# A change to a kernel

A Trainium2 kernel in Tile for eight cores. Each change is traced through the code before it is run; then its result is given, and at the end why.

## The inputs

From the reference program:

~~~python
D_MODEL = 1024
BATCH = 1
SEQ = 1024
DEPTH = 1
CHUNK = 64
MIX_WIDTH = D_MODEL
CONV_WIDTH = MIX_WIDTH // 2
CONV_KERNEL = 31
HGRN_WIDTH = MIX_WIDTH - CONV_WIDTH
HGRN_HEAD_DIM = 128
HGRN_HEADS = HGRN_WIDTH // HGRN_HEAD_DIM
IN_WIDTH = 2 * CONV_WIDTH + 4 * HGRN_WIDTH
D_FF = -(-8 * D_MODEL // (3 * 256)) * 256
N_MOD = 6
EPS = 1e-6
kernel_name = "hymba_conformer_hgrn2_adaln_block"
_drawn_inputs = setup_float32
def setup_float32(seed: int = 0) -> dict:
    key = jax.random.key(0)
    ks = jax.random.split(key, 20)
    nrm = lambda k, shape, s: jax.random.normal(k, shape, jnp.float32) * s
    gain = lambda k, shape: 1.0 + nrm(k, shape, 0.05)
    return {
        "x": nrm(ks[0], (BATCH, SEQ, D_MODEL), 1.0),
        "c": nrm(ks[1], (BATCH, D_MODEL), 1.0),
        "w_ada": nrm(ks[2], (DEPTH, D_MODEL, N_MOD * D_MODEL), D_MODEL ** -0.5),
        "b_ada": nrm(ks[3], (DEPTH, N_MOD * D_MODEL), 0.02),
        "g_pre_mix": gain(ks[4], (DEPTH, D_MODEL)),
        "g_post_mix": gain(ks[5], (DEPTH, D_MODEL)),
        "w_in": nrm(ks[6], (DEPTH, D_MODEL, IN_WIDTH), D_MODEL ** -0.5),
        "conv_w": nrm(ks[7], (DEPTH, CONV_KERNEL, CONV_WIDTH), CONV_KERNEL ** -0.5),
        "conv_b": nrm(ks[8], (DEPTH, CONV_WIDTH), 0.02),
        "conv_ln_g": gain(ks[9], (DEPTH, CONV_WIDTH)),
        "conv_ln_b": nrm(ks[10], (DEPTH, CONV_WIDTH), 0.02),
        "hgrn_lower_bounds": nrm(ks[11], (DEPTH, HGRN_WIDTH), 0.1),
        "hgrn_norm_g": gain(ks[12], (DEPTH, HGRN_HEAD_DIM)),
        "w_out": nrm(ks[13], (DEPTH, MIX_WIDTH, D_MODEL), MIX_WIDTH ** -0.5),
        "g_pre_ffn": gain(ks[14], (DEPTH, D_MODEL)),
        "g_post_ffn": gain(ks[15], (DEPTH, D_MODEL)),
        "w_ffn_in": nrm(ks[16], (DEPTH, D_MODEL, 2 * D_FF), D_MODEL ** -0.5),
        "w_ffn_out": nrm(ks[17], (DEPTH, D_FF, D_MODEL), D_FF ** -0.5),
    }
def setup_float32(seed=0):
    import zlib
    import numpy as np
    out = dict(_drawn_inputs(seed))
    spreads = {}
    factors = {'conv_b': 6.503, 'conv_ln_g': 2.985, 'conv_ln_b': 8.0, 'hgrn_norm_g': 3.073}
    for name, (base, spread) in spreads.items():
        noise = np.random.default_rng([zlib.crc32(name.encode()), seed]).standard_normal(out[name].shape)
        drawn = base * np.exp(spread * noise) if base else spread * noise
        out[name] = __import__('jax').numpy.asarray(drawn.astype(out[name].dtype))
    for name, factor in factors.items():
        out[name] = (out[name] * factor).astype(out[name].dtype)
    return out
def setup_inputs():
    return {k: jnp.asarray(v).astype(jnp.bfloat16) for k, v in setup_float32(0).items()}
~~~

## The kernel

This version passes the check below. Parts that the changes do not touch are left out, as marked.

~~~python
import concourse.bass as bass
import concourse.tile as tile
from concourse import mybir
from concourse.libnrt import (
    TRN2_NUM_CORES_PER_NODE,
    PhysicalAddress,
    get_dma_mask_from_physical,
    logical_to_physical_core_id,
)
BF = mybir.dt.bfloat16
F32 = mybir.dt.float32
I16 = mybir.dt.int16
AF = mybir.ActivationFunctionType
OP = mybir.AluOpType
ALL = [list(range(8))]
EIGHT = ("core_a", "core_b", "hbm")
EPS = 1e-6
P = 128
NODE = TRN2_NUM_CORES_PER_NODE
HALF = 1408
GROUPS = ((0, 3), (3, 3), (6, 3), (9, 2))
OGROUPS = ((0, 4), (4, 4), (8, 3))
def input_shard_spec():
    return {
        "c": (None, EIGHT),
        "w_ada": (None, EIGHT, None),
        "w_ffn_out": (None, "hbm", None),
    }
def phys_of(node_id_4):
    return [logical_to_physical_core_id(lg, node_id_4, trn_type="TRN2") for lg in range(NODE)]
def kernel(tc, ins, outs):
    nc = tc.nc
    x = ins["x"][0]
    out = outs[0]
    V, S, T, G, SY = nc.vector, nc.scalar, nc.tensor, nc.gpsimd, nc.sync
# ... lines 36 to 39 left out
    same = phys_of(0) == phys_of(1)
    narms = NODE if same else 4 * NODE
    def dep(frm, to):
        tc.add_manual_dep(frm.ins, to.ins.name, mybir.DependencyInfo(mybir.DependencyClass.Sync, mybir.DependencyReason.DATA), reason="")
    ET = mybir.EngineType
    with (
# ... lines 46 to 48 left out
        tc.sbuf_pool(name="act", bufs=1) as act,
        tc.sbuf_pool(name="db", bufs=2) as db,
        tc.psum_pool(name="ps", bufs=8) as psp,
    ):
        def bank(shape, dt=F32, name="bank"):
            return psp.tile(shape, dt, name=name, tag="bank")
        hist = []
        small = []
        FLY = (4, 3)
        def psize(ap):
            n = 1
            for d in ap.shape:
                n *= d
            return max(1, round(2 * n / 262144))
        def load(dst, src, gate=None, fly=0):
            size = psize(dst)
            i = SY.dma_start(out=dst, in_=src)
            k, have = len(hist), 0
            while k > 0 and have < (fly or (FLY[0] if len(hist) < 12 else FLY[1])):
                k -= 1
                have += hist[k][1]
            if k > 0:
                dep(i, hist[k - 1][0])
            if gate is not None:
                dep(i, gate)
            hist.append((i, size))
            if small:
                small.pop(0)()
            return i
        def wtile(src, kk, n, name, gate=None, pieces=2):
            t = wt.tile([P, 8 * 512], BF, name=name, tag="w8")
            v = t[:, 0:kk * n].rearrange("p (k n) -> p k n", k=kk)
            st = (kk + pieces - 1) // pieces
            for a in range(0, kk, st):
                b = min(kk, a + st)
                load(v[:, a:b, :], src[:, a:b, :], gate)
                gate = None
            return v
        class Coll:
            def __init__(self, stream, outs_, n=1):
                self.cm = tc.collective(replica_groups=ALL, shared_outs=outs_, sems=n, stream=stream)
                self.cc = self.cm.__enter__()
            def gather(self, recv, send, pat):
                self.cc.remote_dma_broadcast_einops(recv[:], send[:], remote_sem=self.cc.sems[0], repeat=pat)
                self.cc.wait_inc(self.cc.sems[0], 16, acquire=[recv[:]])
                self.close()
            def close(self):
                self.cm.__exit__(None, None, None)
        mr1 = cst.tile([P, 8, 16], F32, name="mr1")
        mr2 = cst.tile([P, 8, 32], F32, name="mr2")
        br = cst.tile([32, P], F32, name="br")
        Sg = act.tile([P, 8, 512], BF, name="Sg", tag="Sg")
        hp = [act.tile([P, 4, P], BF, name=f"hp{i}") for i in range(2)]
        c_m1 = Coll("m1", [mr1[:]])
        wa = act.tile([P, 2048], BF, name="wa", tag="x2")
        ccol = cst.tile([P, 1], BF, name="ccol")
        mhalf = cst.tile([P, 4], F32, name="mhalf")
        V.memset(mhalf[:], -0.5)
        ce = cst.tile([P, 1], F32, name="ce")
        S.activation(ce[:], mhalf[:, 0:1], AF.Exp)
        S.dma_start(out=ccol[:], in_=ins["c"].rearrange("a (p f) -> p (a f)", f=1), allow_slow_non_contiguous=True)
        S.dma_start(out=wa[:, 0:1024], in_=ins["w_ada"][0][:, 0:1024])
        offs = {}
        def rows(names, t, eng):
            row = 0
            for nm in names:
                n = ins[nm].shape[1] // P
                go = lambda o=t[row:row + n, :], nm=nm: eng.dma_start(out=o, in_=ins[nm][0].rearrange("(r p) -> r p", p=P))
                go() if eng is S else small.append(go)
                offs[nm] = (t, row, n)
                row += n
        prmA = cst.tile([56, P], BF, name="prmA")
        rows(("b_ada", "g_pre_mix"), prmA, S)
        pid_s = SY.partition_id()
        xt = cst.tile([P, 1024], BF, name="xt")
        xh = act.tile([32, 1024], BF, name="xh", tag="res")
        cwr = cst.tile([32, 512], BF, name="cwr")
        V.memset(cwr[:], 0.0)
        SY.dma_start(out=xt[:], in_=x[bass.ds(pid_s * 128, 128), :])
        SY.dma_start(out=xh[:], in_=x[bass.ds(((pid_s + 7) % 8) * 128 + 96, 32), :])
        SY.dma_start(out=wa[:, 1024:2048], in_=ins["w_ada"][0][:, 1024:2048])
        w_f = wt.tile([P, 8, 512], BF, name="w_f", tag="w8")
        load(w_f[:, :, 0:256], w_in[:, :, 1536:1792])
        load(w_f[:, 0:4, 256:512], w_in[:, 0:4, 1792:2048])
        def win(c0, name, pc=1, fly=0):
            t = wt.tile([P, 8, 512], BF, name=name, tag="w8")
            for h in range(2):
                for k in range(0, 8, 8 // pc):
                    load(t[:, k:k + 8 // pc, h * 256:h * 256 + 256], w_in[:, k:k + 8 // pc, c0 + h * 256:c0 + h * 256 + 256], None, fly)
            return t
        prmB = cst.tile([33, P], BF, name="prmB")
        cbr = cst.tile([1, 512], BF, name="cbr")
        ones = cst.tile([P, 512], BF, name="ones")
        one1 = ones[:, 0:P]
        V.memset(one1, 1.0)
        onesf = cst.tile([P, P], F32, name="onesf")
        V.memset(onesf[:], 1.0)
        V.memset(ones[:, P:512], 1.0)
        sc = cst.tile([P, 1], BF, name="sc")
        def warm(n, rhs=None):
            pw = bank([P, 512], F32, "pw")
            for _ in range(n):
                T.matmul(pw[:], lhsT=one1, rhs=ones[:] if rhs is None else rhs, start=True, stop=True)
        pw0 = bank([P, P], F32, "pw")
        for _ in range(4):
            T.matmul(pw0[:], lhsT=one1, rhs=one1, start=True, stop=True)
        warm(10)
        identf = cst.tile([P, P], F32, name="identf")
        G.affine_select(out=identf[:], in_=onesf[:], pattern=[[-1, P]], compare_op=OP.is_equal, fill=0.0, base=0, channel_multiplier=1)
        ident = cst.tile([P, P], BF, name="ident")
        V.tensor_copy(out=ident[:], in_=identf[:])
        hd = cst.tile([32, 4], F32, name="hd")
        V.tensor_reduce(out=hd[:], in_=identf[0:32, 0:32].rearrange("p (a h) -> p h a", a=8), axis=mybir.AxisListType.X, op=OP.add)
        msel = cst.tile([32, 8, 4], F32, name="msel")
        G.affine_select(out=msel[:], in_=hd[:].unsqueeze(1).to_broadcast([32, 8, 4]), pattern=[[-4, 8], [0, 4]], compare_op=OP.is_ge, fill=0.0, base=-4, channel_multiplier=1)
        ptab = cst.tile([32, 8], F32, name="ptab")
        G.affine_select(out=ptab[:], in_=onesf[0:32, 0:8], pattern=[[4, 8]], compare_op=OP.is_gt, fill=0.0, base=0, channel_multiplier=-1)
        rtab = cst.tile([P, 8, 8], F32, name="rtab")
        G.affine_select(out=rtab[:], in_=onesf[:, 0:64].rearrange("p (a b) -> p a b", a=8), pattern=[[1, 8], [-1, 8]], compare_op=OP.is_gt, fill=0.0, base=0, channel_multiplier=0)
        G.dma_start(out=cwr[0:31, :], in_=ins["conv_w"][0])
        m32 = cst.tile([P, 32], BF, name="m32")
        with nc.allow_low_precision("0/1 mask"):
            V.tensor_reduce(out=m32[:], in_=identf[:].rearrange("p (r c) -> p c r", r=4), axis=mybir.AxisListType.X, op=OP.add)
        ST = act.tile([P, 4, P], BF, name="ST")
        V.memset(ST[:], 0.0)
        m16 = cst.tile([P, P], I16, name="m16")
        m8 = cst.tile([P, P], I16, name="m8")
        mB = cst.tile([P, P], I16, name="mB")
        def pair_mask(m, lv):
            v = m[:].rearrange("p (n e) -> p n e", e=2 * lv)
            n = 64 // lv
            G.memset(m[:], 0)
            G.memset(v[:, :, lv:2 * lv], 1)
            G.affine_select(out=v, in_=v, pattern=[[-2 * lv, n], [0, 2 * lv]], compare_op=OP.is_ge, fill=0.0, base=0, channel_multiplier=1)
            G.affine_select(out=v, in_=v, pattern=[[2 * lv, n], [0, 2 * lv]], compare_op=OP.is_ge, fill=0.0, base=lv - 1, channel_multiplier=-1)
        def base_mask(m):
            v = m[:].rearrange("p (n e) -> p n e", e=8)
            G.memset(m[:], 1)
            G.affine_select(out=v, in_=v, pattern=[[-8, 16], [0, 8]], compare_op=OP.is_ge, fill=0.0, base=0, channel_multiplier=1)
            G.affine_select(out=v, in_=v, pattern=[[8, 16], [1, 8]], compare_op=OP.is_ge, fill=0.0, base=0, channel_multiplier=-1)
# ... lines 189 to 191 left out
        for lv in (64, 32, 16, 8):
            kL[lv] = act.tile([P, 4, P], BF, name=f"k{lv}")
            qL[lv] = act.tile([P, 4, P], BF, name=f"q{lv}")
# ... lines 195 to 198 left out
        def rstd_rows(ssq, n, scale, name, np_=P):
            v = cst.tile([P, n], F32, name=name + "_v")
            V.tensor_scalar(v[0:np_, :], ssq, scale, EPS, OP.mult, OP.add)
            r = cst.tile([P, n], F32, name=name + "_r")
            G.tensor_tensor(r[0:np_, :], v[0:np_, :], mhalf[0:np_, 0:n], OP.pow)
            rsv[name] = v
            return r[0:np_, :]
        S.activation(ce[:], ccol[:], AF.Exp, scale=-1.0)
        spw = cst.tile([P, 1], F32, name="spw")
        S.activation(spw[:], mhalf[:, 0:1], AF.Softplus)
        cr = cst.tile([P, 1], F32, name="cr")
        V.tensor_scalar(cr[:], ce[:], 1.0, None, OP.add)
        cr2 = cst.tile([P, 1], F32, name="cr2")
        V.reciprocal(cr2[:], cr[:])
        V.tensor_tensor(sc[:], ccol[:], cr2[:], OP.mult)
        pid_v = V.partition_id()
        msel2 = cst.tile([32, 32], F32, name="msel2")
        V.tensor_scalar(msel2[:], msel[:].rearrange("p a b -> p (a b)"), ptab[:, bass.ds(pid_v, 1)], None, OP.mult)
        rsel = cst.tile([P, 8], F32, name="rsel")
        V.tensor_copy(out=rsel[:], in_=rtab[:].rearrange("p a b -> p (a b)")[:, bass.ds(pid_v * 8, 8)])
        junkh = act.tile([32, 1024], BF, name="junkh", tag="hh")
        ssh = cst.tile([32, 1], F32, name="ssh")
        V.scalar_tensor_tensor(junkh[:], xh[:], 1.0, xh[:], OP.mult, OP.mult, accum_out=ssh[:])
        junk = act.tile([P, 1024], BF, name="junk", tag="junk")
        ssx = cst.tile([P, 1], F32, name="ssx")
# ... lines 224 to 226 left out
        def pcol(nm):
            t, o, n = offs[nm]
            return prmT[t.name][:, o:o + n]
        def ptrans(t, n, name):
            r = cst.tile([P, n], F32, name=name)
            pp = bank([P, n], BF, "pp")
            T.transpose(pp[:], t[:], ident[0:n, 0:n])
            prmT[t.name] = r
            return pp, r
        def pcopy(pp, r):
            return V.tensor_copy(out=r[:], in_=pp[:])
        modc = cst.tile([P, 48], F32, name="modc")
        def mod_mm(w, n):
            pm = bank([P, n], F32, "pm")
            for j in range(n):
                T.matmul(pm[:, j:j + 1], lhsT=w[:, j * P:(j + 1) * P], rhs=sc[:], start=True, stop=True)
            return pm
        def mod_send(pm, n, coll, recv):
            send = cst.tile([P, n], F32, name=f"ms{n}")
            V.tensor_copy(out=send[:], in_=pm[:])
            coll.gather(recv, send, "R p f -> S p R f")
        def mod_recv(recv, j0, n):
            mt = cst.tile([P, n], F32, name=f"mt{n}")
            V.tensor_reduce(out=mt[:], in_=recv[:].rearrange("p r j -> p j r"), axis=mybir.AxisListType.X, op=OP.add)
            V.tensor_tensor(modc[:, j0:j0 + n], mt[:], pcol("b_ada")[:, j0:j0 + n], OP.add)
        pm_1 = mod_mm(wa, 16)
        mod_send(pm_1, 16, c_m1, mr1)
        gz = cst.tile([P, 4], F32, name="gz")
# ... lines 255 to 258 left out
        cwT = cst.tile([P, 4, 32], BF, name="cwT")
# ... lines 260 to 263 left out
        wU = cst.tile([P, 4, 4, 8], BF, name="wU")
# ... lines 265 to 271 left out
        dgu = [cst.tile([P, 4, 8, 32], BF, name=f"dgu{b}") for b in range(4)]
        def diag(b, eng):
            eng.tensor_tensor(dgu[b][:], wU[:, :, b, :].unsqueeze(3).to_broadcast([P, 4, 8, 32]), m32[:].unsqueeze(1).unsqueeze(1).to_broadcast([P, 4, 8, 32]), OP.mult)
# ... lines 275 to 290 left out
        xn = act.tile([P, 1024], BF, name="xn", tag="xn")
        V.tensor_scalar(xn[:], xt[:], rx, None, OP.mult)
        xhn = act.tile([32, 1024], BF, name="xhn", tag="ef")
        S.activation(xhn[:], xh[:], AF.Copy, scale=rh)
        mod_recv(mr1, 0, 16)
        A1 = cst.tile([P, 8], F32, name="A1")
# ... lines 297 to 305 left out
        hTs = [act.tile([P, 4, 160], BF, name=f"hT{i}", tag=f"hT{i}") for i in range(2)]
        def hTk(k):
            return hTs[k // 4][:, k % 4, :]
        KORD = (4, 5, 0, 6, 1, 7, 2, 3)
# ... lines 310 to 315 left out
        hh = act.tile([P, 8, 32], F32, name="hh", tag="hh")
# ... lines 317 to 319 left out
        def zT(w, name, z=None, bs_=range(4)):
            z = bank([P, 4, P], F32, name) if z is None else z
            for b in bs_:
                for i, k in enumerate(KORD):
                    T.matmul(z[:, b, :], lhsT=w[:, k, b * P:(b + 1) * P], rhs=hTk(k)[:, 32:160], start=(i == 0), stop=(i == 7))
            return z
        def D(shape, name, tag="D"):
            return db.tile(shape, F32, name=name, tag=tag)
# ... lines 328 to 331 left out
        srst = cst.tile([P, 4, P], BF, name="srst")
        V.memset(srst[:], 1.0)
        V.memset(srst[:, :, 0:1], 0.0)
        u = act.tile([P, 4, 162], BF, name="u")
        V.memset(u[:, :, 160:162], 0.0)
        zc = act.tile([P, 512], F32, name="zc", tag="zc")
        V.tensor_scalar(zc[:], zf[:].rearrange("p h t -> p (h t)"), -20.0, None, OP.max)
        L = act.tile([P, 512], F32, name="L", tag="L")
        S.activation(L[:], zc[:], AF.Softplus, scale=-1.0)
        ce2 = cst.tile([P, 1], F32, name="ce2")
        S.activation(ce2[:], L[:, 0:1], AF.Exp)
        nb = act.tile([P, 4, P], F32, name="nb", tag="nb")
        zk = act.tile([P, 512], F32, name="zk", tag="junk")
        G.tensor_tensor(zk[:], zc[:], L[:], OP.add)
        V.tensor_tensor_scan(nb[:].rearrange("p h t -> p (h t)"), srst[:].rearrange("p h t -> p (h t)"), L[:], 0.0, OP.mult, OP.add)
        nbe = cst.tile([P, 4], F32, name="nbe")
        V.tensor_copy(out=nbe[:], in_=nb[:, :, 127])
        De = D([P, 4, P], "De")
        V.tensor_tensor(De[:], nb[:], nb[:, :, 127:128].to_broadcast([P, 4, P]), OP.subtract)
        kT = act.tile([P, 4, P], BF, name="kT")
        S.activation(kT[:].rearrange("p h t -> p (h t)"), zk[:], AF.Exp, scale=-1.0)
        Ee = db.tile([P, 4, P], BF, name="Ee", tag="E")
        S.activation(Ee[:], De[:], AF.Exp)
        EL = {}
        def level(lv, eng, tag):
            nbl = 64 // lv
            Dl = D([P, 4 * nbl, 2, lv], "Dl" + tag, tag)
            v4 = nb[:].rearrange("p h (b e s) -> p (h b) e s", e=2, s=lv)
            ref = v4[:, :, 0, lv - 1:lv].to_broadcast([P, 4 * nbl, lv])
            eng.tensor_tensor(Dl[:, :, 0, :], v4[:, :, 0, :], ref, OP.subtract)
            eng.tensor_tensor(Dl[:, :, 1, :], ref, v4[:, :, 1, :], OP.subtract)
            EL[lv] = Dl
        def level_exp(lv):
            E = act.tile([P, 4, P], BF, name=f"E{lv}")
            S.activation(E[:].rearrange("p h t -> p (h t)"), EL[lv][:].rearrange("p a b c -> p (a b c)"), AF.Exp)
            EL[lv] = E
        def half_of(t, lv, e):
            return t[:].rearrange("p h (b e s) -> p (h b) e s", e=2, s=lv)[:, :, e, :]
        def klev(lv, eng):
            eng.tensor_tensor(half_of(kL[lv], lv, 0), half_of(kT, lv, 0), half_of(EL[lv], lv, 0), OP.mult)
        level(64, V, "D")
        kt = act.tile([P, 4, P], BF, name="kt")
# ... lines 374 to 376 left out
        DB = act.tile([P, 64, 8], F32, name="DB", tag="ddG")
# ... lines 378 to 385 left out
        for i in range(2):
            t = db.tile([P, 2, 160], F32, name="tg", tag="cg")
# ... lines 388 to 391 left out
        bs = cst.tile([4, P], F32, name="bs")
        V.tensor_copy(out=bs[:], in_=pe_[:])
# ... lines 394 to 401 left out
        vt = act.tile([P, 512], BF, name="vt")
# ... lines 403 to 405 left out
        Eq = act.tile([P, 4, P], BF, name="Eq")
        S.activation(Eq[:], nb[:], AF.Exp, scale=-1.0)
        EBk = db.tile([P, 4, P], BF, name="EBk", tag="E")
        S.activation(EBk[:].rearrange("p h t -> p (h t)"), DB[:].rearrange("p a b -> p (a b)"), AF.Exp)
        EBq = act.tile([P, 4, P], BF, name="EBq")
# ... lines 411 to 414 left out
        ktok = act.tile([P, 4, P], BF, name="ktok")
        V.tensor_copy(out=ktok[:], in_=pkt[:])
        zv = [bank([P, 2, 160], F32, "zv") for _ in range(2)]
        def zv_block(b):
            for k in KORD:
                T.matmul(zv[b // 2][:, b % 2, :], lhsT=w_v[:, k, b * P:(b + 1) * P], rhs=hTk(k), start=(k == KORD[0]), stop=(k == KORD[7]))
# ... lines 421 to 424 left out
        Ss = act.tile([P, 512], BF, name="Ss")
        V.tensor_copy(out=Ss[:], in_=pS[:])
# ... lines 427 to 435 left out
        C0 = cst.tile([P, 32], F32, name="C0")
# ... lines 437 to 444 left out
        C = cst.tile([P, 8, 4], F32, name="C")
        UA = [act.tile([P, 2, 2, 156], BF, name=f"UA{i}") for i in range(2)]
        UD = [act.tile([P, 2, 2, 156], BF, name=f"UD{i}") for i in range(2)]
        def shift(i):
            pus = []
            for r in range(4):
                pus.append(bank([P, 2, 156], F32, "pus"))
            for e in range(2):
                for r in range(4):
                    for q in range(4):
                        T.matmul(pus[r][32 * q:32 * q + 32, e, :], lhsT=ident[32 * r:32 * r + 32, 32 * r:32 * r + 32], rhs=u[32 * r:32 * r + 32, 2 * i + e, 2 + q:158 + q], start=True, stop=True)
            return pus
        def shift_evac(i, pus, eng):
            for r in range(2):
                if eng is S:
                    S.activation(UA[i][:, r, :, :], pus[r][:], AF.Copy)
                else:
                    V.tensor_copy(out=UD[i][:, r, :, :], in_=pus[2 + r][:])
        pu0 = shift(0)
        shift_evac(0, pu0, V)
        shift_evac(0, pu0, S)
        V.tensor_tensor(C[:], C0[:].rearrange("p (a b) -> p a b", a=8), rsel[:].unsqueeze(2).to_broadcast([P, 8, 4]), OP.mult)
        zq = zT(w_q, "zq", None, (0, 1))
        pu1 = shift(1)
# ... lines 469 to 472 left out
        kB = act.tile([P, 4, P], BF, name="kB")
        V.tensor_tensor(kB[:], kT[:], EBk[:], OP.mult)
        py = bank([P, 4, P], F32, "py")
        def conv(b):
            T.matmul(py[:, b, :], lhsT=cbr[:, b * P:(b + 1) * P], rhs=ones[0:1, 0:P], start=True, stop=False)
            for j in range(8):
                for r in range(4):
                    src = UA[b // 2][:, r, b % 2, :] if r < 2 else UD[b // 2][:, r - 2, b % 2, :]
                    T.matmul(py[32 * r:32 * r + 32, b, :], lhsT=dgu[b][:, r, j, :], rhs=src[:, 4 * j:4 * j + 128], start=False, stop=(j == 7))
        zT(w_q, "zq", zq, (2, 3))
        conv(0)
# ... lines 484 to 486 left out
        SgP = act.tile([P, 7, 2, P], BF, name="SgP", tag="x2")
        SgD = act.tile([P, 7, P], BF, name="SgD", tag="xn")
        SgA = act.tile([P, 7, P], BF, name="SgA", tag="junk")
        def sgp(h):
            G.tensor_tensor(SgP[:, :, h, :], Sg[:, 0:7, (2 + h) * P:(3 + h) * P], C[:, 0:7, 2 + h:3 + h].to_broadcast([P, 7, P]), OP.mult)
        def sga(rs):
            for r in rs:
                S.activation(SgA[:, r, :], Sg[:, r, P:2 * P], AF.Copy, scale=C[:, r, 1:2])
        def Sgr(r, h):
            return SgD[:, r, :] if h == 0 else SgA[:, r, :] if h == 1 else SgP[:, r, h - 2, :]
        sgp(0)
        sgp(1)
        qT = act.tile([P, 4, P], BF, name="qT")
        S.activation(qT[:], zq[:], AF.Silu)
        sga(range(4))
        def qmul(lv):
            V.tensor_tensor(half_of(qL[lv], lv, 1), half_of(qT, lv, 1), half_of(EL[lv], lv, 1), OP.mult)
        for lv in (64, 32, 16, 8):
            qmul(lv)
        qB = act.tile([P, 4, P], BF, name="qB")
        V.tensor_tensor(qB[:], qT[:], EBq[:], OP.mult)
        qt = act.tile([P, 4, P], BF, name="qt")
        V.tensor_tensor(qt[:], qT[:], Eq[:], OP.mult)
        for r in range(7):
            V.tensor_scalar(SgD[:, r, :], Sg[:, r, 0:P], C[:, r, 0:1], None, OP.mult)
        yb = act.tile([P, 4, P], BF, name="yb", tag="yb")
        S.activation(yb[:], py[:], AF.Copy)
        sga(range(4, 7))
        mu = act.tile([P, P], BF, name="mu")
        yc = act.tile([P, 4, P], BF, name="yc")
        y2 = act.tile([P, 4, P], BF, name="y2", tag="y2")
        def ln_sums():
            pmu = bank([P, P], F32, "pmu")
            for b in range(4):
                T.matmul(pmu[:], lhsT=one1, rhs=yb[:, b, :], start=(b == 0), stop=(b == 3))
            V.tensor_scalar(mu[:], pmu[:], 1.0 / 512, None, OP.mult)
            V.tensor_tensor(yc[:], yb[:], mu[:].unsqueeze(1).to_broadcast([P, 4, P]), OP.subtract)
            V.tensor_tensor(y2[:], yc[:], yc[:], OP.mult)
        def ln_var():
            pv = bank([P, 1], F32, "pv")
            for b in range(4):
                T.matmul(pv[:], lhsT=y2[:, b, :], rhs=one1[:, 0:1], start=(b == 0), stop=(b == 3))
            return rstd_rows(pv[:], 1, 1.0 / 512, "rv")
        def row_diag(g_post, gate0, name):
            col = cst.tile([P, 8], F32, name=name + "c")
            V.tensor_tensor(col[:], modc[:, gate0:gate0 + 8], pcol(g_post), OP.mult)
            dd = act.tile([P, 8, P], BF, name="dd" + name, tag="ddG")
            G.affine_select(out=dd[:], in_=col[:].unsqueeze(2).to_broadcast([P, 8, P]), pattern=[[0, 8], [-1, P]], compare_op=OP.is_equal, fill=0.0, base=0, channel_multiplier=1)
            return dd
        def row_mm(dd):
            pb2 = [bank([P, 512], F32, "pb") for _ in range(2)]
            for hf in range(2):
                T.matmul(pb2[hf][:], lhsT=one1, rhs=dd[:, 4 * hf:4 * hf + 4, :].rearrange("p a b -> p (a b)"), start=True, stop=True)
            return pb2
        def row_bcast(dd, name):
            r = cst.tile([P, 1024], BF, name=name, tag=name)
            for hf in range(2):
                pb = bank([P, 512], F32, "pb")
                T.matmul(pb[:], lhsT=one1, rhs=dd[:, 4 * hf:4 * hf + 4, :].rearrange("p a b -> p (a b)"), start=True, stop=True)
                S.activation(r[:, hf * 512:hf * 512 + 512], pb[:], AF.Copy)
            return r
        def score(kk, qq):
            psB = bank([P, 4, P], F32, "psB")
            for h in range(4):
                T.matmul(psB[:, h, :], lhsT=kk[:, h, :], rhs=qq[:, h, :], start=True, stop=True)
            return psB
        def pred(m, psB):
            V.copy_predicated(ST[:], m[:].unsqueeze(1).to_broadcast([P, 4, P]), psB[:])
        psx16 = score(kL[16], qL[16])
        psx8 = score(kL[8], qL[8])
        ln_sums()
        psA = bank([P, 4, P], F32, "psA")
        for h in range(4):
            T.matmul(psA[0:64, h, 64:128], lhsT=kL[64][:, h, 0:64], rhs=qL[64][:, h, 64:128], start=True, stop=True)
            for b in range(2):
                o = 64 * b
                T.matmul(psA[o:o + 32, h, o + 32:o + 64], lhsT=kL[32][:, h, o:o + 32], rhs=qL[32][:, h, o + 32:o + 64], start=True, stop=True)
        S.activation(ST[0:64, :, 64:128], psA[0:64, :, 64:128], AF.Copy)
        S.activation(ST[0:32, :, 32:64], psA[0:32, :, 32:64], AF.Copy)
        S.activation(ST[64:96, :, 96:128], psA[64:96, :, 96:128], AF.Copy)
        psxB = score(kB, qB)
        rv = ln_var()
        pm_2 = mod_mm(wa2.rearrange("p k n -> p (k n)"), 32)
        pred(m16, psx16)
        mod_send(pm_2, 32, c_m2, mr2)
        c_h2 = Coll("h2", [hp[i][:] for i in range(2)], 2)
        ddv = act.tile([P, P], F32, name="ddv", tag="dd")
        V.tensor_scalar(ddv[:], identf[:], rv[:, 0:1], None, OP.mult)
        zo = bank([P, 4, P], F32, "zo")
        def zo_blocks(bs_):
            for b in bs_:
                for i, k in enumerate(KORD):
                    T.matmul(zo[:, b, :], lhsT=w_og[:, k, b * P:(b + 1) * P], rhs=hTk(k)[:, 32:160], start=(i == 0), stop=(i == 7))
        zo_blocks((0, 1))
        pr = bank([P, P], F32, "pr")
        T.matmul(pr[:], lhsT=onesf[:], rhs=ddv[:], start=True, stop=True)
        pred(m8, psx8)
        yn = act.tile([P, 4, P], F32, name="yn", tag="ef")
        V.tensor_tensor(yn[:], yc[:], pr[:].unsqueeze(1).to_broadcast([P, 4, P]), OP.mult)
        mixA = act.tile([P, 4, P], BF, name="mixA")
        mixB = act.tile([P, 4, P], BF, name="mixB")
        lg, lb = pcol("conv_ln_g"), pcol("conv_ln_b")
        for b in range(4):
            S.activation(mixA[:, b, :], yn[:, b, :], AF.Silu, scale=lg[:, b:b + 1], bias=lb[:, b:b + 1])
        pred(mB, psxB)
        po = bank([P, 4, P], F32, "po")
        for h in (0, 2, 1, 3):
            for r in range(7):
                T.matmul(po[:, h, :], lhsT=Sgr(r, h), rhs=qt[:, h, :], start=(r == 0 and h == 0), stop=False)
        for h in range(4):
            T.matmul(po[:, h, :], lhsT=vt[:, h * P:(h + 1) * P], rhs=ST[:, h, :], start=False, stop=(h == 3))
        mod_recv(mr2, 16, 32)
        ddG1 = row_diag("g_post_mix", 16, "G1")
        A2 = cst.tile([P, 8], F32, name="A2")
        V.scalar_tensor_tensor(A2[:], modc[:, 32:40], 1.0, pcol("g_pre_ffn"), OP.add, OP.mult)
        sh2 = modc[:, 24:32]
        osq = act.tile([P, 4, P], BF, name="osq")
        S.activation(osq[:], po[:], AF.Square)
        PIECES = ((0, 512), (512, 256), (768, 256))
        pm = [bank([P, n], F32, f"pm{i}") for i, (_, n) in enumerate(PIECES)]
        def wo_mm(i, ks):
            c0, n = PIECES[i]
            w = (w_o0, w_o1, w_o1)[i]
            for k in ks:
                mx = mixA if k < 4 else mixB
                T.matmul(pm[i][:], lhsT=mx[:, k % 4, :], rhs=w[:, k, c0 % 512:c0 % 512 + n], start=(k == 0), stop=(k == 7))
        zo_blocks((2, 3))
        pos = bank([P, 4], F32, "pos")
        for h in range(4):
            T.matmul(pos[:, h:h + 1], lhsT=osq[:, h, :], rhs=one1[:, 0:1], start=True, stop=True)
        ro = rstd_rows(pos[:], 4, 1.0 / 128, "ro")
        sg = act.tile([P, 4, P], F32, name="sg", tag="zc")
        S.activation(sg[:], zo[:], AF.Silu)
        G1 = row_bcast(ddG1, "G1")
        S.activation(spw[:], ssx[:], AF.Sqrt)
        ng = pcol("hgrn_norm_g")
        og = act.tile([P, 4, P], F32, name="og", tag="L")
        V.scalar_tensor_tensor(og[:], po[:], ng, sg[:], OP.mult, OP.mult)
        ddo = act.tile([P, 4, P], BF, name="ddo", tag="dd")
        for i in range(4):
            V.tensor_scalar(ddo[:, i, :], ident[:], ro[:, i:i + 1], None, OP.mult)
        wo_mm(0, range(4))
        wo_mm(1, range(4))
        pro = [bank([P, 2, P], F32, "pro") for _ in range(2)]
        for i in range(2):
            T.matmul(pro[i][:], lhsT=one1, rhs=ddo[:, 2 * i:2 * i + 2, :], start=True, stop=True)
            V.tensor_tensor(mixB[:, 2 * i:2 * i + 2, :], og[:, 2 * i:2 * i + 2, :], pro[i][:], OP.mult)
        wo_mm(2, range(4))
        ddG2 = row_diag("g_post_ffn", 40, "G2")
        def accum(acc, ss, i, scale, first, name):
            v = cst.tile([P, 1], F32, name=f"{name}{i}")
            if acc is None and first is None:
                V.tensor_scalar(v[:], ss[:, i:i + 1], scale, None, OP.mult)
            else:
                V.tensor_scalar(v[:], ss[:, i:i + 1], scale, first if acc is None else acc[:], OP.mult, OP.add)
            return v
        def rsqrt(ss, acc, name):
            d = cst.tile([P, 1], F32, name=name + "d")
            S.activation(d[:], ss, AF.Sqrt, scale=1.0 / 1024, bias=acc[:])
            r = cst.tile([P, 1], F32, name=name)
            V.reciprocal(r[:], d[:])
            return r[:]
        ss2 = cst.tile([P, 3], F32, name="ss2")
        sy = cst.tile([P, 3], F32, name="sy")
        sxy = cst.tile([P, 3], F32, name="sxy")
        junkd = act.tile([P, 512], BF, name="junkd", tag="y2")
        junk = act.tile([P, 1024], BF, name="junk_", tag="junk")
        x2 = act.tile([P, 1024], F32, name="x2", tag="x2")
        psl = [slice(c0, c0 + n) for c0, n in PIECES]
        yg = act.tile([P, 1024], F32, name="yg", tag="Sg")
        def gated(i):
            V.tensor_tensor(yg[:, psl[i]], pm[i][:], G1[:, psl[i]], OP.mult)
        def cross(i):
            V.scalar_tensor_tensor(junkd[:, 0:PIECES[i][1]], yg[:, psl[i]], 2.0, xt[:, psl[i]], OP.mult, OP.mult, accum_out=sxy[:, i:i + 1])
        def sqy(i):
            S.activation(junk[:, psl[i]], yg[:, psl[i]], AF.Square, accum_out=sy[:, i:i + 1])
        def sqm(i):
            S.activation(junk[:, psl[i]], pm[i][:], AF.Square, accum_out=ss2[:, i:i + 1])
        def resid(i):
            V.scalar_tensor_tensor(x2[:, psl[i]], yg[:, psl[i]], rm, xt[:, psl[i]], OP.mult, OP.add)
        epsc = cst.tile([P, 1], F32, name="epsc")
        G.memset(epsc[:], EPS)
        xb = act.tile([P, 1024], BF, name="xb", tag="ef")
        xa = [act.tile([P, 4, 132], BF, name=f"xa{i}") for i in range(2)]
        for i in range(2):
            V.tensor_copy(out=xa[i][:, :, 128], in_=sh2[:, 4 * i:4 * i + 4])
        def resid_b(i):
            V.scalar_tensor_tensor(xb[:, psl[i]], yg[:, psl[i]], rm, xt[:, psl[i]], OP.mult, OP.add)
        for i in range(3):
            wo_mm(i, range(4, 8))
            sqm(i)
        am = accum(None, ss2, 0, 1.0 / 1024, EPS, "am")
        gated(0)
        gated(1)
        am = accum(am, ss2, 1, 1.0 / 1024, EPS, "am")
        rmd = cst.tile([P, 1], F32, name="rmd")
        S.activation(rmd[:], ss2[:, 2:3], AF.Sqrt, scale=1.0 / 1024, bias=am[:])
        gated(2)
        rmt = cst.tile([P, 1], F32, name="rm")
        V.reciprocal(rmt[:], rmd[:])
        rm = rmt[:]
        wxy = act.tile([P, 512], F32, name="wxy", tag="zc")
        G.tensor_tensor(wxy[:], yg[:, 0:512], xt[:, 0:512], OP.mult)
        sqy(0)
        sqy(1)
        sqy(2)
        for i in range(3):
            resid_b(i)
        warm(4)
        pb2 = row_mm(ddG2)
        ph2 = [bank([P, 4, P], BF, "ph2") for _ in range(2)]
        for k in range(8):
            T.transpose(ph2[k // 4][:, k % 4, :], xb[:, k * P:(k + 1) * P], ident[:])
        for k in range(4):
            S.activation(xa[0][:, k, 0:128], ph2[0][:, k, :], AF.Copy, scale=A2[:, k:k + 1])
        V.tensor_tensor(xa[1][:, :, 0:128], ph2[1][:], A2[:, 4:8].unsqueeze(2).to_broadcast([P, 4, P]), OP.mult)
        S.activation(junk[:, 0:512], wxy[:], AF.Copy, scale=2.0, accum_out=sxy[:, 0:1])
        cross(1)
        cross(2)
        cyy = cst.tile([P, 1], F32, name="cyy")
        V.tensor_reduce(out=cyy[:], in_=sy[:], axis=mybir.AxisListType.X, op=OP.add)
        cxy = cst.tile([P, 1], F32, name="cxy")
        V.tensor_reduce(out=cxy[:], in_=sxy[:], axis=mybir.AxisListType.X, op=OP.add)
        c1 = cst.tile([P, 1], F32, name="c1")
        V.scalar_tensor_tensor(c1[:], cyy[:], rm, cxy[:], OP.mult, OP.add)
        c2 = cst.tile([P, 1], F32, name="c2")
        V.scalar_tensor_tensor(c2[:], c1[:], rm, ssx[:], OP.mult, OP.add)
        r2 = rsqrt(c2[:], epsc, "r2")
        ddr = act.tile([P, P], F32, name="ddr", tag="dd")
        V.tensor_scalar(ddr[:], identf[:], r2, None, OP.mult)
        S.activation(spw[:], ssx[:], AF.Silu)
        r2b = cst.tile([P, P], F32, name="r2b")
        h2T = [act.tile([P, 4, P], BF, name=f"h2T{i}") for i in range(2)]
        def norm_rows():
            prr = bank([P, P], F32, "prr")
            T.matmul(prr[:], lhsT=onesf[:], rhs=ddr[:], start=True, stop=True)
            S.activation(r2b[:], prr[:], AF.Copy)
            for i in range(2):
                V.tensor_tensor(h2T[i][:], xa[i][:, :, 0:128], r2b[:].unsqueeze(1).to_broadcast([P, 4, P]), OP.mult)
            for k in range(4):
                S.activation(h2T[0][:, k, :], h2T[0][:, k, :], AF.Identity, bias=sh2[:, k:k + 1])
                V.tensor_scalar(h2T[1][:, k, :], h2T[1][:, k, :], sh2[:, 4 + k:5 + k], None, OP.add)
        G2 = cst.tile([P, 1024], BF, name="G2")
        def p2p(coll, pieces, to_of, wait_on):
            cc = coll.cc
            for arm in tc.SwitchCoreId([mybir.EngineType.Pool], n=narms):
                rank = arm.logical % 8
                base = arm.logical - rank
                tab = phys_of(arm.node_id_4 & 1)
                def ph_(r):
                    return tab[(base + r) % NODE]
                ps, pd = arm.pa.phys, ph_(to_of(rank))
                pa = PhysicalAddress.from_phys(pd)
                tot = sum(bin(get_dma_mask_from_physical(ph_(r), ph_(rank))).count("1") for r in range(8) if to_of(r) == rank)
                for i, (o, dst_of, src_ap) in enumerate(pieces):
                    cc.remote_dma(dst_of(rank), src_ap, remote_sem=cc.sems[i], pid=pa.pnc, routing_id=pa.rid, dma_engine_mask=get_dma_mask_from_physical(ps, pd))
                if rank in wait_on:
                    for i, (o, _, _) in enumerate(pieces):
                        cc.wait_inc(cc.sems[i], tot, acquire=[o])
            coll.close()
        off = (pid_s % 2) * HALF
        wgs, wus, wos = [], [], []
        for b0, n in GROUPS:
            wgs.append(wtile(w_fi[:, :, bass.ds(off + b0 * P, n * P)], 8, n * P, "wg", None, 4))
            wus.append(wtile(w_fi[:, :, bass.ds(off + (2816 + b0 * P), n * P)], 8, n * P, "wu", None, 4))
        for b0, n in OGROUPS:
            wos.append(wtile(w_fo[:, b0:b0 + n, :], n, 1024, "wo"))
        hid_o = act.tile([P, 11, P], BF, name="hid_o", tag="hido")
        bgu = cst.tile([P, 4, 2, 3], F32, name="bgu")
        zs = {}
        def ffn_mm(who, g, j):
            b0, n = GROUPS[g]
            w = (wgs, wus)[j][g]
            m = 129 if who == "o" else 128
            src = xa if who == "o" else hp
            pz = bank([P, 3, 132], F32, "pg" if j == 0 else "pu")
            first = g == 0 and j == 0
            for i in range(8 * n):
                k, b = (i // n, i % n) if first else (i % 8, i // 8)
                T.matmul(pz[:, b, 0:m], lhsT=w[:, k, b * P:(b + 1) * P], rhs=src[k // 4][:, k % 4, 0:m], start=(i == 0 if first else k == 0), stop=(i == 8 * n - 1 if first else k == 7))
            zs[who, g, j] = pz
        def ffn_evac(who, g):
            b0, n = GROUPS[g]
            z = [zs[who, g, j] for j in range(2)]
            if who == "p":
                sgt = db.tile([P, 4, P], F32, name="sgt", tag="D")
                S.activation(sgt[:, 0:n, :], z[0][:, 0:n, 0:128], AF.Silu)
                V.tensor_tensor(hid_p[:, b0:b0 + n, :], sgt[:, 0:n, :], z[1][:, 0:n, 0:128], OP.mult)
                return
            tz = []
            for j in range(2):
                V.tensor_copy(out=bgu[:, g, j, 0:n], in_=z[j][:, 0:n, 128])
                t = db.tile([P, 4, P], F32, name="tz", tag=("DP", "D")[j])
                V.tensor_tensor(t[:, 0:n, :], z[j][:, 0:n, 0:128], r2b[:].unsqueeze(1).to_broadcast([P, n, P]), OP.mult)
                tz.append(t)
            sgt = act.tile([P, 3, P], F32, name="sgt", tag=("zc", "nb")[g % 2])
            for b in range(n):
                S.activation(sgt[:, b, :], tz[0][:, b, :], AF.Silu, bias=bgu[:, g, 0, b:b + 1])
            for b in range(n):
                V.scalar_tensor_tensor(hid_o[:, b0 + b, :], tz[1][:, b, :], bgu[:, g, 1, b:b + 1], sgt[:, b, :], OP.add, OP.mult)
        def ffn(who, g):
            ffn_mm(who, g, 0)
            ffn_mm(who, g, 1)
            ffn_evac(who, g)
        def ffn_out(hid, yy, c0, n, extra=None):
            for b in range(11):
                g, bb = b // 4, b % 4
                T.matmul(yy[:], lhsT=hid[:, b, :], rhs=wos[g][:, bb, c0:c0 + n], start=(b == 0), stop=(b == 10 and extra is None))
            if extra is not None:
                T.matmul(yy[:], lhsT=ident[:], rhs=extra, start=False, stop=True)
        fin = [cst.tile([P, 3 + i, 1024], BF, name=f"fin{i}", tag=f"dg{i}") for i in range(2)]
        ffn_mm("o", 0, 0)
        ffn_mm("o", 0, 1)
        norm_rows()
        PAIR = list(range(8))
        p2p(c_h2, [(hp[i][:], (lambda r, i=i: hp[i][:]), h2T[i][:]) for i in range(2)], lambda r: r ^ 1, PAIR)
        yrecv = act.tile([P, 1024], BF, name="yrecv", tag="L")
        c_yx = Coll("yx", [yrecv[:]])
        ffn_evac("o", 0)
        for i in range(3):
            resid(i)
        hid_p = act.tile([P, 11, P], BF, name="hid_p", tag="Sg")
        ffn("o", 1)
        for hf in range(2):
            S.activation(G2[:, hf * 512:hf * 512 + 512], pb2[hf][:], AF.Copy)
        ffn_mm("o", 2, 0)
        ffn("p", 0)
        ffn_mm("o", 2, 1)
        ffn_evac("o", 2)
        for who, g in (("p", 1), ("p", 2), ("p", 3), ("o", 3)):
            ffn(who, g)
        S.activation(spw[:], ssx[:], AF.Sqrt)
        yp = [bank([P, 512], F32, "yp") for _ in range(2)]
        ysend = act.tile([P, 1024], BF, name="ysend", tag="xn")
        ffn_out(hid_p, yp[0], 0, 512)
        V.tensor_copy(out=ysend[:, 0:512], in_=yp[0][:])
        ffn_out(hid_p, yp[1], 512, 512)
        V.tensor_copy(out=ysend[:, 512:1024], in_=yp[1][:])
        p2p(c_yx, [(yrecv[:], lambda r: yrecv[:], ysend[:])], lambda r: r ^ 1, PAIR)
        c_fin = Coll("fin", [f[:] for f in fin], 4)
        yo = [bank([P, n], F32, "yo") for _, n in PIECES]
        ss4 = cst.tile([P, 3], F32, name="ss4")
        ysum = act.tile([P, 1024], F32, name="ysum", tag="dd")
        res = act.tile([P, 1024], BF, name="res", tag="res")
        aq = None
        for i, (c0, n) in enumerate(PIECES):
            sl = slice(c0, c0 + n)
            ffn_out(hid_o, yo[i], c0, n, yrecv[:, sl])
            S.activation(junk[:, sl], yo[i][:], AF.Square, accum_out=ss4[:, i:i + 1])
            if i < 2:
                aq = accum(aq, ss4, i, 1.0 / 1024, EPS, "aq")
            else:
                ry = rsqrt(ss4[:, 2:3], aq, "ry")
            V.tensor_tensor(ysum[:, sl], yo[i][:], G2[:, sl], OP.mult)
        for hf in range(2):
            sl = slice(hf * 512, hf * 512 + 512)
            V.scalar_tensor_tensor(res[:, sl], ysum[:, sl], ry, x2[:, sl], OP.mult, OP.add)
        cc = c_fin.cc
        for arm in tc.SwitchCoreId([mybir.EngineType.Pool], n=narms):
# ... lines 846 to 849 left out
            pa = PhysicalAddress.from_phys(pd)
            g = 0 if rank < 4 else 1
            if rank > 0:
                for i in range(2):
                    sl = slice(i * 512, i * 512 + 512)
                    cc.remote_dma(fin[g][:, rank - (1, 4)[g], sl], res[:, sl], remote_sem=cc.sems[2 * g + i], pid=pa.pnc, routing_id=pa.rid, dma_engine_mask=get_dma_mask_from_physical(arm.pa.phys, pd))
            else:
                cc.wait_entry_barrier(synchronizes=[fin[0][:], fin[1][:]])
                for q in range(2):
# ... lines 859 to 874 left out
~~~

## The check

Each version is built for the chip and then run in the instruction-level simulator with its race detector on. The run must end, and the outputs must be finite and agree with the reference within bounds. A version can fail by a data race, a semaphore race, a deadlock, NaN or inf, wrong values, a read of memory that it has not written, or a refusal by the build. The simulator fills memory that was never written with NaN and refuses most reads of bytes that still belong to an earlier tile. Tile gives a tile its slot at its first write; tiles of one tag take their slots in the order in which the code first writes them, while other ready work may be reordered; a deadlock over slots is found when the kernel is built. The race detector takes semaphore waits and drains, with what follows from them, as order. Queue order serves between TensorE's matmuls and transposes, except in the row-tile case below; on another engine it does not order a compute instruction's write after an earlier compute instruction's read, whatever the distance. It also counts as data races, when nothing orders them, two engines on one PSUM bank and 32-partition quadrant, reads included; two matmuls from different row tiles of one tiling mode into one bank and quadrant; and two Pool instructions in which different Q7 cores both read or both write the same 16 partitions, the cores being counted from each operand's start partition. A wait on an engine's compute instruction covers its earlier compute instructions. Most reads of SBUF or PSUM bytes last written under another tensor's name are refused, padding included.

## Change 1, to the kernel above

~~~diff
--- before.py
+++ after.py
@@ -98,7 +98,8 @@
         mr2 = cst.tile([P, 8, 32], F32, name="mr2")
         br = cst.tile([32, P], F32, name="br")
         Sg = act.tile([P, 8, 512], BF, name="Sg", tag="Sg")
-        hp = [act.tile([P, 4, P], BF, name=f"hp{i}") for i in range(2)]
+        hp = [act.tile([P, 4, 130], BF, name=f"hp{i}") for i in range(2)]
+        r2p = cst.tile([P, P], F32, name="r2p")
         c_m1 = Coll("m1", [mr1[:]])
         wa = act.tile([P, 2048], BF, name="wa", tag="x2")
         ccol = cst.tile([P, 1], BF, name="ccol")
@@ -569,7 +570,7 @@
         pm_2 = mod_mm(wa2.rearrange("p k n -> p (k n)"), 32)
         pred(m16, psx16)
         mod_send(pm_2, 32, c_m2, mr2)
-        c_h2 = Coll("h2", [hp[i][:] for i in range(2)], 2)
+        c_h2 = Coll("h2", [hp[0][:], hp[1][:], r2p[:]], 3)
         ddv = act.tile([P, P], F32, name="ddv", tag="dd")
         V.tensor_scalar(ddv[:], identf[:], rv[:, 0:1], None, OP.mult)
         zo = bank([P, 4, P], F32, "zo")
@@ -653,7 +654,7 @@
         junk = act.tile([P, 1024], BF, name="junk_", tag="junk")
         x2 = act.tile([P, 1024], F32, name="x2", tag="x2")
         psl = [slice(c0, c0 + n) for c0, n in PIECES]
-        yg = act.tile([P, 1024], F32, name="yg", tag="Sg")
+        yg = act.tile([P, 1024], BF, name="yg", tag="Sg")
         def gated(i):
             V.tensor_tensor(yg[:, psl[i]], pm[i][:], G1[:, psl[i]], OP.mult)
         def cross(i):
@@ -666,40 +667,41 @@
             V.scalar_tensor_tensor(x2[:, psl[i]], yg[:, psl[i]], rm, xt[:, psl[i]], OP.mult, OP.add)
         epsc = cst.tile([P, 1], F32, name="epsc")
         G.memset(epsc[:], EPS)
-        xb = act.tile([P, 1024], BF, name="xb", tag="ef")
-        xa = [act.tile([P, 4, 132], BF, name=f"xa{i}") for i in range(2)]
+        xa = [act.tile([P, 4, 130], BF, name=f"xa{i}") for i in range(2)]
         for i in range(2):
+            V.memset(xa[i][:, :, 128:130], 0.0)
             V.tensor_copy(out=xa[i][:, :, 128], in_=sh2[:, 4 * i:4 * i + 4])
-        def resid_b(i):
-            V.scalar_tensor_tensor(xb[:, psl[i]], yg[:, psl[i]], rm, xt[:, psl[i]], OP.mult, OP.add)
         for i in range(3):
             wo_mm(i, range(4, 8))
             sqm(i)
+        ph2 = [bank([P, 4, P], F32, "ph2") for _ in range(2)]
+        def x2_mm(src, rhs, ks, last):
+            for k in ks:
+                T.matmul(ph2[k // 4][:, k % 4, :], lhsT=src[:, k * P:(k + 1) * P], rhs=rhs, start=(not last and k % 4 == 0), stop=(last and k % 4 == 3))
+        x2_mm(xt, ident[:], range(8), False)
         am = accum(None, ss2, 0, 1.0 / 1024, EPS, "am")
         gated(0)
+        am = accum(am, ss2, 1, 1.0 / 1024, EPS, "am")
         gated(1)
-        am = accum(am, ss2, 1, 1.0 / 1024, EPS, "am")
         rmd = cst.tile([P, 1], F32, name="rmd")
         S.activation(rmd[:], ss2[:, 2:3], AF.Sqrt, scale=1.0 / 1024, bias=am[:])
-        gated(2)
         rmt = cst.tile([P, 1], F32, name="rm")
         V.reciprocal(rmt[:], rmd[:])
         rm = rmt[:]
+        ddm = cst.tile([P, P], BF, name="ddm")
+        V.tensor_scalar(ddm[:], ident[:], rm, None, OP.mult)
+        gated(2)
         wxy = act.tile([P, 512], F32, name="wxy", tag="zc")
         G.tensor_tensor(wxy[:], yg[:, 0:512], xt[:, 0:512], OP.mult)
         sqy(0)
-        sqy(1)
-        sqy(2)
-        for i in range(3):
-            resid_b(i)
-        warm(4)
+        warm(2)
         pb2 = row_mm(ddG2)
-        ph2 = [bank([P, 4, P], BF, "ph2") for _ in range(2)]
-        for k in range(8):
-            T.transpose(ph2[k // 4][:, k % 4, :], xb[:, k * P:(k + 1) * P], ident[:])
+        x2_mm(yg, ddm[:], range(8), True)
         for k in range(4):
             S.activation(xa[0][:, k, 0:128], ph2[0][:, k, :], AF.Copy, scale=A2[:, k:k + 1])
         V.tensor_tensor(xa[1][:, :, 0:128], ph2[1][:], A2[:, 4:8].unsqueeze(2).to_broadcast([P, 4, P]), OP.mult)
+        sqy(1)
+        sqy(2)
         S.activation(junk[:, 0:512], wxy[:], AF.Copy, scale=2.0, accum_out=sxy[:, 0:1])
         cross(1)
         cross(2)
@@ -716,16 +718,10 @@
         V.tensor_scalar(ddr[:], identf[:], r2, None, OP.mult)
         S.activation(spw[:], ssx[:], AF.Silu)
         r2b = cst.tile([P, P], F32, name="r2b")
-        h2T = [act.tile([P, 4, P], BF, name=f"h2T{i}") for i in range(2)]
         def norm_rows():
             prr = bank([P, P], F32, "prr")
             T.matmul(prr[:], lhsT=onesf[:], rhs=ddr[:], start=True, stop=True)
             S.activation(r2b[:], prr[:], AF.Copy)
-            for i in range(2):
-                V.tensor_tensor(h2T[i][:], xa[i][:, :, 0:128], r2b[:].unsqueeze(1).to_broadcast([P, 4, P]), OP.mult)
-            for k in range(4):
-                S.activation(h2T[0][:, k, :], h2T[0][:, k, :], AF.Identity, bias=sh2[:, k:k + 1])
-                V.tensor_scalar(h2T[1][:, k, :], h2T[1][:, k, :], sh2[:, 4 + k:5 + k], None, OP.add)
         G2 = cst.tile([P, 1024], BF, name="G2")
         def p2p(coll, pieces, to_of, wait_on):
             cc = coll.cc
@@ -760,30 +756,26 @@
             m = 129 if who == "o" else 128
             src = xa if who == "o" else hp
             pz = bank([P, 3, 132], F32, "pg" if j == 0 else "pu")
-            first = g == 0 and j == 0
-            for i in range(8 * n):
-                k, b = (i // n, i % n) if first else (i % 8, i // 8)
-                T.matmul(pz[:, b, 0:m], lhsT=w[:, k, b * P:(b + 1) * P], rhs=src[k // 4][:, k % 4, 0:m], start=(i == 0 if first else k == 0), stop=(i == 8 * n - 1 if first else k == 7))
+            for k in range(8):
+                for b in range(n):
+                    T.matmul(pz[:, b, 0:m], lhsT=w[:, k, b * P:(b + 1) * P], rhs=src[k // 4][:, k % 4, 0:m], start=(k == 0 and b == 0), stop=(k == 7 and b == n - 1))
             zs[who, g, j] = pz
         def ffn_evac(who, g):
             b0, n = GROUPS[g]
             z = [zs[who, g, j] for j in range(2)]
-            if who == "p":
-                sgt = db.tile([P, 4, P], F32, name="sgt", tag="D")
-                S.activation(sgt[:, 0:n, :], z[0][:, 0:n, 0:128], AF.Silu)
-                V.tensor_tensor(hid_p[:, b0:b0 + n, :], sgt[:, 0:n, :], z[1][:, 0:n, 0:128], OP.mult)
-                return
+            hid, rb = (hid_o, r2b) if who == "o" else (hid_p, r2p)
             tz = []
             for j in range(2):
-                V.tensor_copy(out=bgu[:, g, j, 0:n], in_=z[j][:, 0:n, 128])
+                if who == "o":
+                    V.tensor_copy(out=bgu[:, g, j, 0:n], in_=z[j][:, 0:n, 128])
                 t = db.tile([P, 4, P], F32, name="tz", tag=("DP", "D")[j])
-                V.tensor_tensor(t[:, 0:n, :], z[j][:, 0:n, 0:128], r2b[:].unsqueeze(1).to_broadcast([P, n, P]), OP.mult)
+                V.tensor_tensor(t[:, 0:n, :], z[j][:, 0:n, 0:128], rb[:].unsqueeze(1).to_broadcast([P, n, P]), OP.mult)
                 tz.append(t)
             sgt = act.tile([P, 3, P], F32, name="sgt", tag=("zc", "nb")[g % 2])
             for b in range(n):
                 S.activation(sgt[:, b, :], tz[0][:, b, :], AF.Silu, bias=bgu[:, g, 0, b:b + 1])
             for b in range(n):
-                V.scalar_tensor_tensor(hid_o[:, b0 + b, :], tz[1][:, b, :], bgu[:, g, 1, b:b + 1], sgt[:, b, :], OP.add, OP.mult)
+                V.scalar_tensor_tensor(hid[:, b0 + b, :], tz[1][:, b, :], bgu[:, g, 1, b:b + 1], sgt[:, b, :], OP.add, OP.mult)
         def ffn(who, g):
             ffn_mm(who, g, 0)
             ffn_mm(who, g, 1)
@@ -799,7 +791,7 @@
         ffn_mm("o", 0, 1)
         norm_rows()
         PAIR = list(range(8))
-        p2p(c_h2, [(hp[i][:], (lambda r, i=i: hp[i][:]), h2T[i][:]) for i in range(2)], lambda r: r ^ 1, PAIR)
+        p2p(c_h2, [(hp[i][:], (lambda r, i=i: hp[i][:]), xa[i][:]) for i in range(2)] + [(r2p[:], lambda r: r2p[:], r2b[:])], lambda r: r ^ 1, PAIR)
         yrecv = act.tile([P, 1024], BF, name="yrecv", tag="L")
         c_yx = Coll("yx", [yrecv[:]])
         ffn_evac("o", 0)
@@ -807,13 +799,10 @@
             resid(i)
         hid_p = act.tile([P, 11, P], BF, name="hid_p", tag="Sg")
         ffn("o", 1)
+        ffn("p", 0)
         for hf in range(2):
             S.activation(G2[:, hf * 512:hf * 512 + 512], pb2[hf][:], AF.Copy)
-        ffn_mm("o", 2, 0)
-        ffn("p", 0)
-        ffn_mm("o", 2, 1)
-        ffn_evac("o", 2)
-        for who, g in (("p", 1), ("p", 2), ("p", 3), ("o", 3)):
+        for who, g in (("p", 1), ("o", 2), ("p", 2), ("p", 3), ("o", 3)):
             ffn(who, g)
         S.activation(spw[:], ssx[:], AF.Sqrt)
         yp = [bank([P, 512], F32, "yp") for _ in range(2)]
~~~

### Trace

1. Hunks in order:
 - `hp` grows from [P,4,P] to [P,4,130] BF, and `r2p` [P,P] F32 is new in `cst`.
 - `c_h2` lists three outputs and three semaphores.
 - `yg` becomes BF, under tag Sg.
 - `xb` and `resid_b` go. `xa` shrinks to 130 columns and gains a memset of 128:130.
 - `ph2` becomes F32, is written earlier, and is filled by `x2_mm` in two passes. `ddm` [P,P] BF is new, and `sqy(1)`, `sqy(2)` move later.
 - `h2T` and its arithmetic leave `norm_rows`.
 - `ffn_mm` now has k as the outer loop, with one start and one stop per bank.
 - `ffn_evac` takes one path for "o" and "p", choosing `hid` and `rb`. `bgu` is written only for "o".
 - The p2p pieces become `xa[0]`, `xa[1]` and `r2b`.
 - The order of ffn calls changes to o0, o1, p0, p1, o2, p2, p3, o3.

2. Space: `hp` adds 2 × 4 × 2 × 2 = 32 bytes, `r2p` 512 and `ddm` 256, 800 bytes per partition in all. The two `h2T` tiles free 2048 and `xa` frees 32. The sum falls.

3. Does `x2_mm` accumulate properly? `ph2[i]` is 4 × 128 × 4 = 2048 bytes, one bank. In the first pass k=0 has `start` true, so it clears the bits of the bank and writes columns 0:128. k=1, 2, 3 have start false and land on columns whose bits are clear, so they overwrite. k=4 starts the second bank in the same way and k=7 ends the pass. In the second pass `start=(not last and ...)` is false for every k, so each matmul adds; stop is true at k=3 and k=7. The Trainium skill's PSUM page states this clear, overwrite and add rule per bank and quadrant. Other banks may start groups in between, since the zero region is one bank.

4. Are its values right? `xt[:, kP:(k+1)P]` transposed times `ident` gives feature by token. The second term is yg[t,f] × rm[t], because `ddm` is `ident` scaled per partition by `rm`. The sum is x + yg·rm, which `xb` used to hold. Both operands are BF in each pass. `ddm` is made after `rm`, and `yg` in full by gated(2), before the second pass. VectorE reads `ph2[1]` and ScalarE `ph2[0]`, different banks, with SBUF outputs.

5. Could the banks run out? When `ph2` is first written, the three `pm` banks are live. The two `pro` banks go with the `mixB` products. `pw` adds one and `pb2` two, making 3 + 2 + 1 + 2 = 8 even if all overlap. `pm` frees at gated(2) and `ph2` at the `xa` writes. `pb2` then stays until the G2 copies, whose only inputs are the results of the row matmuls. With two banks held, six serve pg, pu and prr, and each of those is read by its own evacuation. No cycle appears.

6. `xa` columns: the memset writes 128:130, then the copy writes 128, both on VectorE through tracked tiles. Columns 0:128 are written for all four k on each half. The whole 130 columns are thus written before `xa[i][:]` is sent. `r2b` is written by `norm_rows`, called before the p2p. Reads of `xa` by the "o" matmuls with m=129 stay within bounds.

7. The exchange: three pieces pair with `cc.sems[0..2]`, and `for i, (o, _, _) in enumerate(pieces)` waits on each, acquiring `hp[0]`, `hp[1]` and `r2p`. Source and destination shapes match, [P,4,130] BF twice and [P,P] F32 once. "p" matmuls read columns 0:128 of `hp`, and the p evacuation reads `r2p`, after that wait.

8. `ffn_mm`: for n=3 the bank starts at k=0,b=0 and stops at k=7,b=2. At k=0, b=1 and b=2 find clear bits and overwrite. At k=3 all add. For n=2 the last is k=7,b=1. pz rows are 3 × 132 × 4 = 1584 bytes, within a bank.

9. The meaning of the bias for "p": weights are chosen by `off = (pid_s % 2) * HALF`, and the partner's tokens go through this core's weights. The bias shift·W therefore depends only on this core's weights, so the "o" bias suits "p" too, provided it exists already.

10. Does it exist already? The only writer of `bgu` is `V.tensor_copy(out=bgu[:, g, j, 0:n], ...)` under `if who == "o"`. Every evacuation reads `bias=bgu[:, g, 0, b:b + 1]` and `bgu[:, g, 1, b:b + 1]`. By hand:
 - o0 writes g=0 and o1 writes g=1; p0 and p1 then read those.
 - o2 writes g=2 before p2 reads it, since the list is `(("p", 1), ("o", 2), ("p", 2), ("p", 3), ("o", 3))`.
 - p3 reads `bgu[:, 3, 0, 0:2]` and `bgu[:, 3, 1, 0:2]`. The writer of g=3 is o3, which comes after it.

11. Could reordering put o3's copy before p3's reads? Tile tracks accesses in the order in which the code issues them, so the later copy is a write after p3's read and has to wait for it. Could anything else have filled those bytes? `bgu` is a `cst` tile with its own name and no memset in the printed lines. Its slot came at the o0 copy, which writes [:, 0] only. The g=3 cells, 2 × 3 floats per partition, hold the initial fill. The first read is `S.activation(sgt[:, 0, :], tz[0][:, 0, :], AF.Silu, bias=bgu[:, 3, 0, 0:1])` in p3, on all eight cores.

12. Remaining spots: the tz tags DP and D and the sgt tags zc and nb each have readers that finish within one evacuation, and `wxy` in zc is consumed earlier on the ScalarE path. `hid_p` takes tag Sg after `resid`, which is the last reader of `yg`. Those close.

13. Weighing: the PSUM accumulation, the exchange and the space all hold. The read of `bgu[:, 3]` in p3 precedes its sole write on every schedule. The forecast is a failure at that read of never-written SBUF. The fill being NaN, it would otherwise carry NaN through Silu into `hid_p` columns 9 and 10 and on into `ysend`; the unwritten read itself is met first.

Verdict before the run: it reads memory that it has not written, or goes out of bounds (chance of passing: 4 in 100).

### Result

The version read memory that it had not written, or went out of bounds.

~~~text
concourse.bass_interp.WorkerFailure: Worker process crashed during simulation: 1 (exit code 1), 2 (exit code 1), 3 (exit code 1), 5 (exit code 1), 6 (exit code 1), 7 (exit code 1), 8 (exit code 1)
Worker 1 raised RuntimeError: Attempt to read data for sbuf tensor bgu_1279 (id: 189) accessed memory that's uninitialized
(The other workers' errors are in this exception's `raised`, and on stderr.)
~~~

## Trying a fix

Steps 10 and 11 found this fault. The message's `bgu_1279` is the `bgu` tile: p3 reads its g=3 cells while their only writer, the o3 copy under `if who == "o"`, is issued later. The repair must issue o3 before p3, so the call list is the place; groups 0 to 2 already have that order.

~~~diff
--- before.py
+++ after.py
@@ -803,5 +803,5 @@
         for hf in range(2):
             S.activation(G2[:, hf * 512:hf * 512 + 512], pb2[hf][:], AF.Copy)
-        for who, g in (("p", 1), ("o", 2), ("p", 2), ("p", 3), ("o", 3)):
+        for who, g in (("p", 1), ("o", 2), ("p", 2), ("o", 3), ("p", 3)):
             ffn(who, g)
         S.activation(spw[:], ssx[:], AF.Sqrt)
~~~

Each group's "o" evacuation now writes `bgu` before the "p" one reads it, and the tracked read waits for the copy. Both group 3 calls use the same weights and the same `nb` tag, each releasing what it takes, so no slot or bank count grows. `hid_p` is still complete before `ffn_out`. What remains is a fault that the first one hid, such as in the three-piece exchange or the rounding of `yg` to BF; neither looks likely. Chance of passing: 87 in 100.

The patched version passed the check.

The run confirms that with o3 issued before p3 every `bgu` cell that is read has been written, and that the outputs agree within bounds; the patched version was not run on a chip. The patch cures the fault and keeps every part of the change. It gives up only the place of p3 ahead of o3, so `hid_p` is now completed after the o3 call in code order. The repair did not have to change the order, as the try says it must: a separate fill of `bgu` for "p" would be another place to mend, at the cost of repeated work.

## Why change 1 failed

The deciding rule comes from the check's statement: a version can fail by a read of memory that it has not written, and here the activation's read of its bias is refused. Tile orders a read only after writes issued before it, so a later copy cannot supply it.

Before the change the "p" branch of `ffn_evac` took Silu of `z[0]` with no bias and returned before any `bgu` access, because the shift was already in `h2T`, so p3 could stand ahead of o3.

A chip could be harmed too (not run): it would take whatever bytes lay in those cells as the gate and up biases of two blocks of `hid_p`, so `ysend` to the partner could be wrong.

The trace in hindsight. The forecast was right. Step 10 decided it, by listing the `bgu` writers and readers group by group; step 11 ruled out a reordering that might save it, and step 9 shows why the "o" bias is the right value once written. Recounted: `hp` grows 2 × 4 × 2 × 2 = 32 bytes, 800 with `r2p` and `ddm`; `xa` shrinks 32, `h2T` frees 2048; a `ph2` bank is 2048 bytes, a `pz` tile 1584; in group 3 four of the six cells are read, since n is 2. The patched version settles the doubts on banks, accumulation and the three-semaphore exchange for the simulator only; it differs in the order of two calls.

To carry over. When a branch that computed its own result is merged into a path reading a per-group side buffer that only the other branch fills, list writer and reader for every group in call order, the last group included.
